# A change to a kernel

A Trainium2 kernel in Tile. Each change is traced through the code before it is run; then its result is given, and at the end why.

## The reference

~~~python
import jax, jax.numpy as jnp
from jax import lax
import numpy as np
D_MODEL = 1024
BATCH = 1
SEQ = 1024
DEPTH = 1
GRID_W = 64
HEAD_DIM = 64
D_MIX = D_MODEL
A_HEADS = 8
A_KV_HEADS = 2
B_HEADS = 8
A_WIDTH = A_HEADS * HEAD_DIM
A_KV_WIDTH = A_KV_HEADS * HEAD_DIM
B_WIDTH = B_HEADS * HEAD_DIM
SPLITS = (A_WIDTH, A_KV_WIDTH, A_KV_WIDTH, A_WIDTH, B_WIDTH, B_WIDTH, B_WIDTH, B_WIDTH)
D_IN = sum(SPLITS)
Q_BLOCK = 128
AXIS_DIM = HEAD_DIM // 2
ROPE_PAIRS = AXIS_DIM // 2
ROPE_THETA = 10000.0
NA_KH = 8
NA_KW = 16
NA_COL_BLOCK = 16
NA_BAND = NA_COL_BLOCK + NA_KW
EPS = 1e-6
kernel_name = "hymba_gqa_axialrope_natten_encoder"
def _rmsnorm(x, gain):
    x32 = x.astype(jnp.float32)
    y = x32 * lax.rsqrt(jnp.mean(x32 * x32, axis=-1, keepdims=True) + EPS)
    return (y * gain.astype(jnp.float32)).astype(x.dtype)
def _axial_rope_tables(seq, dtype):
    t = jnp.arange(seq, dtype=jnp.int32)
    row = (t // GRID_W).astype(jnp.float32)
    col = (t % GRID_W).astype(jnp.float32)
    inv = ROPE_THETA ** (-jnp.arange(ROPE_PAIRS, dtype=jnp.float32) * (2.0 / AXIS_DIM))
    ang_r = row[:, None] * inv[None, :]
    ang_c = col[:, None] * inv[None, :]
    ang = jnp.concatenate([ang_r, ang_r, ang_c, ang_c], axis=-1)
    return jnp.cos(ang)[:, None, :].astype(dtype), jnp.sin(ang)[:, None, :].astype(dtype)
def _rotate_half_axial(x):
    shp = x.shape
    xr = x.reshape(shp[:-1] + (2, 2, ROPE_PAIRS))
    x1 = xr[..., 0, :]
    x2 = xr[..., 1, :]
    return jnp.stack([-x2, x1], axis=-2).reshape(shp)
def _gqa_blocked(q, k, v):
    b, s, h, d = q.shape
    hk = k.shape[2]
    g = h // hk
    nb = s // Q_BLOCK
    qb = q.reshape(b, nb, Q_BLOCK, hk, g, d).transpose(1, 0, 2, 3, 4, 5)
    scale = d ** -0.5
    def block(qi):
        sc = jnp.einsum('bqkgd,bskd->bkgqs', qi, k).astype(jnp.float32) * scale
        p = jax.nn.softmax(sc, axis=-1).astype(v.dtype)
        return jnp.einsum('bkgqs,bskd->bqkgd', p, v)
    o = lax.map(block, qb)
    return o.transpose(1, 0, 2, 3, 4, 5).reshape(b, s, h * d)
def _neighbourhood_attn(q, k, v, rpb):
    b, s, h, d = q.shape
    rows = s // GRID_W
    kh = min(NA_KH, rows)
    n_cb = GRID_W // NA_COL_BLOCK
    qg = q.reshape(b, rows, GRID_W, h, d)
    kg = k.reshape(b, rows, GRID_W, h, d)
    vg = v.reshape(b, rows, GRID_W, h, d)
    c = np.arange(GRID_W)
    col_start = np.clip(c - NA_KW // 2, 0, GRID_W - NA_KW)
    band_start = np.clip(np.arange(n_cb) * NA_COL_BLOCK - NA_KW // 2, 0, GRID_W - NA_BAND)
    band_cols = band_start[:, None] + np.arange(NA_BAND)[None, :]
    qc = c.reshape(n_cb, NA_COL_BLOCK)
    qcs = col_start.reshape(n_cb, NA_COL_BLOCK)
    kc = band_cols[:, None, :]
    col_valid = (kc >= qcs[..., None]) & (kc < qcs[..., None] + NA_KW)
    col_idx = np.clip(kc - qc[..., None] + (NA_KW - 1), 0, 2 * NA_KW - 2)
    rpb_col = rpb[:, :, col_idx]
    mask = jnp.asarray(col_valid[:, :, None, :])
    scale = d ** -0.5
    def row_block(args):
        r, q_row = args
        r0 = jnp.clip(r - kh // 2, 0, rows - kh)
        k_rows = lax.dynamic_slice_in_dim(kg, r0, kh, axis=1)
        v_rows = lax.dynamic_slice_in_dim(vg, r0, kh, axis=1)
        k_band = jnp.take(k_rows, band_cols, axis=2)
        v_band = jnp.take(v_rows, band_cols, axis=2)
        qb = q_row.reshape(b, n_cb, NA_COL_BLOCK, h, d)
        sc = jnp.einsum('bjqhd,bkjchd->bhjqkc', qb, k_band).astype(jnp.float32) * scale
        row_idx = r0 + jnp.arange(kh) - r + (NA_KH - 1)
        bias = rpb_col[:, row_idx].transpose(0, 2, 3, 1, 4)
        sc = jnp.where(mask, sc + bias.astype(jnp.float32), -jnp.inf)
        p = jax.nn.softmax(sc, axis=(-2, -1)).astype(v.dtype)
        o = jnp.einsum('bhjqkc,bkjchd->bjqhd', p, v_band)
        return o.reshape(b, GRID_W, h * d)
    o = lax.map(row_block, (jnp.arange(rows), qg.transpose(1, 0, 2, 3, 4)))
    return o.transpose(1, 0, 2, 3).reshape(b, s, h * d)
def setup_inputs(seed: int = 0) -> dict:
    key = jax.random.key(seed)
    ks = jax.random.split(key, 9)
    x = jax.random.normal(ks[0], (BATCH, SEQ, D_MODEL), jnp.float32)
    norm_gain = 1.0 + 0.02 * jax.random.normal(ks[1], (DEPTH, D_MODEL), jnp.float32)
    w_in = jax.random.normal(ks[2], (DEPTH, D_MODEL, D_IN), jnp.float32) * D_MODEL ** -0.5
    q_norm_a = 1.0 + 0.02 * jax.random.normal(ks[3], (DEPTH, HEAD_DIM), jnp.float32)
    k_norm_a = 1.0 + 0.02 * jax.random.normal(ks[4], (DEPTH, HEAD_DIM), jnp.float32)
    na_rpb = 0.02 * jax.random.normal(ks[5], (DEPTH, B_HEADS, 2 * NA_KH - 1, 2 * NA_KW - 1), jnp.float32)
    w_out = jax.random.normal(ks[6], (DEPTH, D_MIX, D_MODEL), jnp.float32) * D_MIX ** -0.5
    final_norm_gain = 1.0 + 0.02 * jax.random.normal(ks[7], (D_MODEL,), jnp.float32)
    return {"x": x, "norm_gain": norm_gain, "w_in": w_in, "q_norm_a": q_norm_a,
            "k_norm_a": k_norm_a, "na_rpb": na_rpb, "w_out": w_out,
            "final_norm_gain": final_norm_gain}
def reference(x, norm_gain, w_in, q_norm_a, k_norm_a, na_rpb, w_out, final_norm_gain):
    b, s, _ = x.shape
    cos, sin = _axial_rope_tables(s, x.dtype)
    split_at = [int(v) for v in np.cumsum(SPLITS)[:-1]]
    for l in range(DEPTH):
        h = _rmsnorm(x, norm_gain[l])
        proj = h @ w_in[l]
        q_a, k_a, v_a, g_a, q_b, k_b, v_b, g_b = jnp.split(proj, split_at, axis=-1)
        q_a = _rmsnorm(q_a.reshape(b, s, A_HEADS, HEAD_DIM), q_norm_a[l])
        k_a = _rmsnorm(k_a.reshape(b, s, A_KV_HEADS, HEAD_DIM), k_norm_a[l])
        q_a = q_a * cos + _rotate_half_axial(q_a) * sin
        k_a = k_a * cos + _rotate_half_axial(k_a) * sin
        v_a = v_a.reshape(b, s, A_KV_HEADS, HEAD_DIM)
        o_a = _gqa_blocked(q_a, k_a, v_a) * jax.nn.silu(g_a)
        o_b = _neighbourhood_attn(q_b.reshape(b, s, B_HEADS, HEAD_DIM),
                                  k_b.reshape(b, s, B_HEADS, HEAD_DIM),
                                  v_b.reshape(b, s, B_HEADS, HEAD_DIM), na_rpb[l])
        o_b = o_b * jax.nn.silu(g_b)
        mixed = jnp.concatenate([o_a, o_b], axis=-1)
        x = x + mixed @ w_out[l]
    return _rmsnorm(x, final_norm_gain)
_drawn_inputs = setup_inputs
def setup_inputs(seed=0):
    import zlib
    import numpy as np
    out = dict(_drawn_inputs(seed))
    spreads = {}
    factors = {'norm_gain': 8.0,
     'q_norm_a': 8.0,
     'k_norm_a': 8.0,
     'na_rpb': 34.614,
     'final_norm_gain': 8.194}
    for name, (base, spread) in spreads.items():
        noise = np.random.default_rng([zlib.crc32(name.encode()), seed]).standard_normal(out[name].shape)
        drawn = base * np.exp(spread * noise) if base else spread * noise
        out[name] = __import__('jax').numpy.asarray(drawn.astype(out[name].dtype))
    for name, factor in factors.items():
        out[name] = (out[name] * factor).astype(out[name].dtype)
    return out
~~~

## The kernel

This version passes the check below.

~~~python
from contextlib import ExitStack
import numpy as np
import concourse.bass as bass
import concourse.tile as tile
from concourse import mybir
from concourse._compat import with_exitstack
F32 = mybir.dt.float32
F16 = mybir.dt.float16
BF16 = mybir.dt.bfloat16
AF = mybir.ActivationFunctionType
OP = mybir.AluOpType
AX = mybir.AxisListType
PSUM = bass.MemoryType.PSUM
P = 128
KC = 8
NU = 8
GC = 256
NH = 8
D = 64
NX = 4
SKEW_A, SKEW_B = 4, 5
FILL_A = [(4, 4.2), (7, 3.4)]
FILL_A_END = 3
FILL_B = [(12, 3.4), (24, 3), (2, 2.5)]
FILL_B_END = 3
SPLIT_AT = (26, 27, 29, 31, 39, 55, 56)
PREP = {2: 4, 3: 0, 4: 2, 12: 0, 13: 0}
NEG = -1.0e38
EPS = 1e-6
LN_P = 14.0 * float(np.log(2.0))
AREA = 34816
SLOTS = {"both": (16384, 2048, 4), "qc": (24576, 2048, 2), "stg1": (28672, 2048, 3), "stg": (16384, 2048, 4),
         "t": (0, 1536, 5), "ptb": (7680, 1536, 5), "ob": (15360, 1024, 1), "th": (22528, 10240, 2), "y": (22528, 2048, 1),
         "p32": (AREA + 14336, 1536, 2)}
BIAS = {(0, 0): ("ar", 16384), (0, 1): ("rq", 8192), (1, 0): 0, (1, 1): 1}
KVA, QA, QB, KB, VB, GA, GB = 0, 1, 3, 5, 7, 11, 9
ROW0 = [min(max(r - 4, 0), 8) for r in range(16)]
class Flow:
    def __init__(self):
        self.slot = 0
        self.due = {}
        self.queue = []
        self.credit = 0.0
    def at(self, delay, pos, fn, *a):
        self.due.setdefault((self.slot + delay, pos), []).append((fn, a))
    def run(self, pos):
        for fn, a in self.due.pop((self.slot, pos), []):
            fn(*a)
    def add(self, *gens):
        self.queue += gens
    def fill(self, n):
        self.credit += n
        while self.credit >= 1.0 and self.queue:
            try:
                next(self.queue[0])
                self.credit -= 1.0
            except StopIteration:
                self.queue.pop(0)
        if not self.queue:
            self.credit = 0.0
    def step(self, n, first=None, second=None, last=None):
        self.run("pre")
        if first:
            first()
        self.run("mid")
        if second:
            second()
        self.run("post")
        self.fill(n)
        if last:
            last()
        self.run("end")
        self.slot += 1
@with_exitstack
def kernel_body(ctx: ExitStack, tc: tile.TileContext, x: bass.AP, w: bass.AP, wo: bass.AP,
                              gain_in: bass.AP, gain_out: bass.AP, qk_gain: bass.AP, rpb: bass.AP,
                              rope: bass.AP, colmask: bass.AP, headmask: bass.AP, out: bass.AP):
    nc = tc.nc
    act, dve, pool, pe, sp = nc.scalar, nc.vector, nc.gpsimd, nc.tensor, nc.sync
    one = ctx.enter_context(tc.tile_pool(name="one", bufs=1))
    wraw = ctx.enter_context(tc.tile_pool(name="wraw", bufs=2))
    whl = ctx.enter_context(tc.tile_pool(name="whl", bufs=2))
    tiny = ctx.enter_context(tc.tile_pool(name="tiny", bufs=8))
    ps_s = ctx.enter_context(tc.tile_pool(name="ps_s", bufs=2, space=PSUM))
    ps_v = ctx.enter_context(tc.tile_pool(name="ps_v", bufs=2, space=PSUM))
    ps_p = ctx.enter_context(tc.tile_pool(name="ps_p", bufs=2, space=PSUM))
    ctx.enter_context(tc.manual_schedule(engines={pe.engine}))
    fl = Flow()
    at = fl.at
    def dap(t, off, ap):
        return bass.AP(tensor=t.tensor, offset=t.offset + off, ap=ap)
    def rows_of(t, u, width, off, n):
        return dap(t, 8 * u * width + off, [[64 * width, 16], [width, 8], [1, n]])
    ar = one.tile([P, 17, 512], F32, name="ar").rearrange("p a b -> p (a b)")
    rq = one.tile([P, 9, 512], F32, name="rq").rearrange("p a b -> p (a b)")
    def carve(store, off, shape, dt):
        n = 4 if dt == F32 else 2
        t = store[:, off // 4:off // 4 + int(np.prod(shape)) * n // 4]
        t = t if n == 4 else t.bitcast(dt)
        if len(shape) == 1:
            return t
        names = "abcdef"[:len(shape)]
        return t.rearrange(f"p ({' '.join(names)}) -> p {' '.join(names)}", **dict(zip(names, shape)))
    def area(off, shape, dt):
        return carve(ar, off, shape, dt)
    turn = {}
    def slot(kind, shape, dt):
        off, size, n = SLOTS[kind]
        k = turn[kind] = turn.get(kind, -1) + 1
        off += k % n * size
        return area(off, shape[1:], dt) if off < AREA else carve(rq, off - AREA, shape[1:], dt)
    def w4(i, shape, dt, name):
        if i >= 4:
            return area((i - 4) * 4096, shape[1:], dt)
        return one.tile(shape, dt, tag=f"w{i}", name=name)
    def r6(i, shape, dt, name):
        if i >= 2:
            return carve(rq, (i - 2) * 6144, shape[1:], dt)
        return one.tile(shape, dt, tag=f"r{i}", name=name)
    def tn(name, n=1, tag="t"):
        return tiny.tile([P, n], F32, tag=tag, name=name)
    raw, wp, late, x2 = {}, {}, {}, {}
    def load_w(g):
        raw[g] = wraw.tile([P, KC, GC], F32, tag="raw", name=f"raw{g}")
        if g in gate:
            pool.tensor_copy(raw[g][:, 0, :1], xr[gate[g]][:, 1:])
        pool.dma_start(raw[g], w[g] if g < 13 else wo[g - 13])
    xts, gate = [], {}
    ones = area(0, [P], F32)[:1]
    grow = one.tile([P, 1024], F32, tag="gain", name="gain_i")[:1]
    gain = ps_s.tile([P, 1024], F32, tag="s", name="gain_p")
    dve.memset(ones, 1.0)
    mh = one.tile([P, NU], F32, name="mh")
    pool.memset(mh, -0.5)
    qkg = one.tile([P, 4, D], F32, name="qkg")
    def load_x(u):
        xts.append(w4(u % NX, [P, 1024], F32, f"x{u}"))
        (act if u == 0 else sp).dma_start(xts[u], rows_of(x, u, 1024, 0, 1024))
    sp.dma_start(grow, dap(gain_in, 0, [[1024, 1], [1, 1024]]))
    load_x(0)
    for c in range(2):
        cs = slice(c * 512, (c + 1) * 512)
        pe.matmul(gain[:, cs], ones, grow[:, cs], start=True, stop=True)
    raw[0] = wraw.tile([P, KC, GC], F32, tag="raw", name="raw0")
    for i in range(2):
        sp.dma_start(raw[0][:, 4 * i:4 * i + 4], w[0, :, 4 * i:4 * i + 4])
    load_x(1)
    raw[1] = wraw.tile([P, KC, GC], F32, tag="raw", name="raw1")
    def load_w1(*cs):
        for i in cs:
            sp.dma_start(raw[1][:, 2 * i:2 * i + 2], w[1, :, 2 * i:2 * i + 2])
    load_w1(*range(2))
    sm = one.tile([P, 96], F32, name="sm")
    S_, RC, EC = 0, 17, 34
    GX, GXI, GQ, GK, SCA = 51, 52, 53, 54, 55
    SCB, NSB, FB, VF = 56, 58, 60, 62
    G2 = 70
    NSA, SHA = 80, 81
    def col(i, n=1):
        return sm[:, i:i + n]
    def scale_gain():
        dve.tensor_reduce(out=col(GXI), in_=gain, axis=AX.X, op=OP.max, apply_absolute_value=True)
        dve.tensor_scalar(col(GXI), col(GXI), 1e-30, 2.0 ** -10, op0=OP.max, op1=OP.mult)
        dve.reciprocal(col(GX), col(GXI))
    tabs = one.tile([P, 4, NU, D], F32, tag="klo", name="tabs")
    def tables_in():
        sp.dma_start(qkg, dap(qk_gain, 0, [[0, P], [D, 4], [1, D]]))
        for k in range(2):
            sp.dma_start(tabs[:, k], rope[k])
    def tables():
        for k, dst in ((0, GQ), (2, GK)):
            dve.tensor_reduce(out=col(dst), in_=qkg[:, k, :], axis=AX.X, op=OP.max, apply_absolute_value=True)
            dve.tensor_scalar(col(dst), col(dst), 1e-30, 2.0 ** -12, op0=OP.max, op1=OP.mult)
        dve.tensor_tensor(col(SCA), col(GQ), col(GK), op=OP.mult)
        dve.tensor_scalar(col(SCA), col(SCA), 0.125, None, op0=OP.mult)
        dve.tensor_scalar(col(NSA), col(SCA), -1.0, None, op0=OP.mult)
        dve.tensor_scalar(col(SHA), col(SCA), 1e-30, -1.0 / LN_P, op0=OP.max, op1=OP.mult)
        dve.reciprocal(col(SHA), col(SHA))
        for dst in (GQ, GK):
            dve.reciprocal(col(dst), col(dst))
        for k in range(4):
            dve.tensor_scalar(qkg[:, k, :], qkg[:, k, :], col(GQ if k < 2 else GK), None, op0=OP.mult)
    def scale_tab(k):
        pool.tensor_tensor(tabs[:, k], tabs[:, k % 2], qkg[:, k:k + 1, :].to_broadcast([P, NU, D]), op=OP.mult)
    hT = [one.tile([P, KC, 1024], F16, tag=f"hT{i}", name=f"hT{i}") for i in range(2)]
    xhl, xr = {}, {}
    def x_sq(u, e):
        xhl[u] = one.tile([P, 2, 1024], F16, tag=f"m{u % 4}", name=f"xhl{u}")
        xr[u] = tn(f"xs{u}", 2, "xs")
        junk = xhl[u][:, 0].bitcast(BF16)
        if e is act:
            act.activation(junk, xts[u], AF.Square, accum_out=xr[u][:, :1])
        else:
            dve.tensor_tensor_reduce(out=junk, in0=xts[u], in1=xts[u], scale=1.0, scalar=0.0, op0=OP.mult,
                                     op1=OP.add, accum_out=xr[u][:, :1])
    def x_rs(u):
        t = xr[u]
        dve.tensor_scalar(t[:, :1], t[:, :1], 1.0 / 1024, EPS, op0=OP.mult, op1=OP.add)
        pool.tensor_tensor(t[:, 1:], t[:, :1], mh[:, :1], op=OP.pow)
        pool.tensor_tensor(t[:, 1:], t[:, 1:], col(GX), op=OP.mult)
    def x_y(u):
        dve.scalar_tensor_tensor(xts[u], xts[u], xr[u][:, 1:], gain, op0=OP.mult, op1=OP.mult)
        act.activation(xhl[u][:, 0], xts[u], AF.Copy)
        x_t(u, 0)
    def x_lo(u, e):
        e.tensor_tensor(xhl[u][:, 1], xts[u], xhl[u][:, 0], op=OP.subtract)
        x_t(u, 1)
    def x_t(u, i):
        sp.dma_start_transpose(hT[i][:, :, u * P:(u + 1) * P], xhl[u][:, i])
    ahead = []
    def proj_tile(name):
        return ahead.pop(0) if ahead else ps_p.tile([P, 2, GC], F32, tag="pj", name=name)
    wss = {}
    def prep_a(g):
        if g < 15:
            t = whl.tile([P, 2, KC, GC], F16, tag="whl", name=f"whl{g}")
        else:
            if g == 15:
                late["w"] = one.tile([P, 2, 2, KC, GC], F16, tag="hT0", name="whl15")
            t = late["w"][:, g - 15]
        wp[g] = (t[:, 0], t[:, 1])
        wss[g] = tn(f"wss{g}", 1, "ws")
        if g:
            act.activation(wp[g][0].bitcast(BF16), raw[g], AF.Square, accum_out=wss[g])
            return
        late["half"] = tn("wssh", 1, "ws")
        act.activation(wp[g][0][:, :4].bitcast(BF16), raw[g][:, :4], AF.Square, accum_out=late["half"])
    def prep_a2(g):
        dve.tensor_tensor_reduce(out=wp[g][0][:, 4:].bitcast(BF16), in0=raw[g][:, 4:], in1=raw[g][:, 4:], scale=1.0,
                                 scalar=late["half"], op0=OP.mult, op1=OP.add, accum_out=wss[g])
    def prep_b(g):
        pt = ahead.append(proj_tile(f"wt{g}")) or ahead[-1]
        top = [a.bitcast(BF16)[:, 1:2] for a in (mh[:, :1], wss[g])]
        pe.matmul(pt[:, 0, :1], top[0].to_broadcast([P, P]), top[1], start=True, stop=True)
        dve.tensor_scalar(wss[g], pt[:, 0, :1], -2.0 ** -27, 1e-30, op0=OP.mult, op1=OP.add)
        pool.tensor_tensor(col(S_ + g), wss[g], mh[:, :1], op=OP.pow)
    def prep_c(g):
        for i in range(0, KC, KC // 2):
            s = slice(i, i + KC // 2)
            act.activation(wp[g][0][:, s], raw[g][:, s], AF.Copy, scale=col(S_ + g))
    def prep_d(g):
        ready.add(g)
        n = KC if g == 0 else KC // 2
        for i in range(0, KC, n):
            s = slice(i, i + n)
            dve.scalar_tensor_tensor(wp[g][1][:, s], raw[g][:, s], col(S_ + g), wp[g][0][:, s], op0=OP.mult, op1=OP.subtract)
        if g > 1:
            prep_e(g)
        if g > 14:
            t = wraw.tile([P, 2, 1024], F32, tag="raw", name=f"x2{g}")
            for i in range(2):
                x2[2 * g - 26 + i] = t[:, i]
                load_x2(2 * g - 26 + i)
    ready = set()
    def prep_e(g):
        dve.reciprocal(col(RC + g), col(S_ + g))
        if g < 13:
            dve.tensor_scalar(col(RC + g), col(RC + g), col(GXI), None, op0=OP.mult)
        if g in (KVA, QA, QA + 1):
            t = col(EC + g)
            dve.reciprocal(t, col(RC + g))
            dve.tensor_tensor(t, t, t, op=OP.mult)
            dve.tensor_scalar(t, t, EPS, None, op0=OP.mult)
        if g >= GB and g < 13:
            dve.tensor_scalar(col(G2 + g - GB), col(RC + g), 0.5, None, op0=OP.mult)
        if g == KB + 1:
            fin_scales()
        if g == GB + 1:
            vfac()
    pend = []
    def prep(g):
        d = PREP.get(g, 1)
        at(d + 1, "pre", prep_a, g)
        at(d + 2, "mid", pend.append, g)
    def sums_now():
        while pend:
            g = pend.pop(0)
            prep_b(g)
            at(1, "pre", prep_c, g)
            at(1, "post", prep_d, g)
            if g + 2 < 17:
                at(2, "pre", load_w, g + 2)
    def fin_scales():
        for hh in range(2):
            t = col(SCB + hh)
            dve.tensor_tensor(t, col(RC + QB + hh), col(RC + KB + hh), op=OP.mult)
            dve.tensor_scalar(t, t, 2.0 ** 28 / 8, None, op0=OP.mult)
            dve.tensor_scalar(col(NSB + hh), t, -1.0, None, op0=OP.mult)
        dve.reciprocal(col(FB, 2), col(SCB, 2))
    def vfac():
        for hh in range(2):
            t = tn(f"vf{hh}", 1, "ws")
            dve.tensor_tensor(t, col(RC + VB + hh), col(G2 + hh), op=OP.mult)
            dve.tensor_scalar(col(VF + 4 * hh, 4), t.to_broadcast([P, 4]), 2.0 ** 14, None, op0=OP.mult)
    def chunks(ops, n, then=None):
        for i in range(0, len(ops), n):
            for o in ops[i:i + n]:
                pe.matmul(*o[0], **o[1])
            if i + n >= len(ops):
                (then or sums_now)()
            elif 2 * i + 2 * n == len(ops) == 24 and n == 3:
                sums_now()
            yield
    def proj_pair(g, up, lhs, evac):
        pt = proj_tile(f"pj{g}_{up}")
        assert g in ready
        hi, lo = wp[g]
        trips = ((0, hi), (0, lo), (1, hi))
        if (g, up) in ((KVA, 0), (QA, 0)):
            seq = [(k, a, b) for a, b in ((0, hi), (1, hi), (0, lo)) for k in range(KC)]
        else:
            seq = [(k, a, b) for k in range(KC) for a, b in trips]
        for i in range(2):
            ops = [((pt[:, i], lhs(a, k, 2 * up + i), b[:, k]), dict(start=n == 0, stop=n == 23))
                   for n, (k, a, b) in enumerate(seq)]
            yield from chunks(ops, 6, (lambda: evac(pt)) if i else None)
    def from_h(a, k, u):
        return hT[a][:, k, u * P:(u + 1) * P]
    kTa = r6(0, [P, NU, 3, P], F16, "kTa")
    va = r6(1, [P, NU, 2, 2, D], F16, "va")
    qTa = [carve(rq, 8192 * i, [NU, 4, P], F16) for i in range(2)]
    klo1 = carve(rq, 16384, [NU, P], F16)
    def norm_rope(g, up, src, nh, kq, done):
        n = 2 * nh
        s3 = src.rearrange("p a (h d) -> p a h d", d=D)
        if g == KVA:
            both = slot("both", [P, 2, 2, nh, D], F32)
        else:
            both = w4((0, 1, 8, 9)[up] if g == QA + 1 else 4 + up, [P, 2, 2, nh, D], F32, f"qn{g}_{up}")
        qn, t2 = both[:, 0], both[:, 1]
        sq = t2
        t = tiny.tile([P, 2, NU], F32, tag="t8", bufs=4, name=f"nt{g}_{up}")
        def a():
            act.activation(qn, s3, AF.Copy)
            act.activation(sq, s3, AF.Square)
        def b():
            dve.tensor_reduce(out=t[:, 0, :n], in_=sq.rearrange("p a h d -> p (a h) d"), axis=AX.X, op=OP.add)
            dve.tensor_scalar(t[:, 0, :n], t[:, 0, :n], 1.0 / D, col(EC + g), op0=OP.mult, op1=OP.add)
            pool.tensor_tensor(t[:, 1, :n], t[:, 0, :n], mh[:, :n], op=OP.pow)
        def c():
            rs = t[:, 1, :n].rearrange("p (a h) -> p a h", a=2)[:, :, :, None].to_broadcast([P, 2, nh, D])
            dve.tensor_tensor(qn, qn, rs, op=OP.mult)
            C = tabs[:, 2 * kq, 2 * up:2 * up + 2, None, :].to_broadcast([P, 2, nh, D])
            Sn = tabs[:, 2 * kq + 1, 2 * up:2 * up + 2, None, :].to_broadcast([P, 2, nh, D])
            for a0, b0 in ((0, 32), (32, 0)):
                pool.tensor_tensor(t2[:, :, :, a0:a0 + 32], qn[:, :, :, b0:b0 + 32], Sn[:, :, :, a0:a0 + 32],
                                   op=OP.mult)
            qc = slot("qc", [P, 2, nh, D], F32)
            dve.tensor_tensor(qc, qn, C, op=OP.mult)
            pool.tensor_tensor(qn, qc, t2, op=OP.add)
        at(1, "pre", a)
        at(1, "mid", b)
        at(1, "post", c)
        done(qn)
    def qa_gen(hh, up):
        def evac(pt):
            g = QA + hh
            stg = slot("stg1", [P, 2, 4, P], F16)
            a, b = (0, D) if hh == 0 else (D, 0)
            def fin(q):
                at(2, "pre", lambda: act.activation(stg[:, :, :, a:a + D], q, AF.Copy))
                at(2, "mid", lambda: dve.tensor_tensor(stg[:, :, :, b:b + D], q, stg[:, :, :, a:a + D], op=OP.subtract))
                def tr():
                    sp.dma_start_transpose(qTa[hh][:, 2 * up:2 * up + 2].rearrange("p i h t -> p (i h) t"),
                                           stg.rearrange("p i a b -> p (i a b)"))
                at(2, "post", tr)
            norm_rope(g, up, pt, 4, 0, fin)
        yield from proj_pair(QA + hh, up, from_h, evac)
    def kva_gen(up):
        def evac(pt):
            both = slot("stg1", [P, 8, P], F16)
            stg, stg_l = both[:, :6].rearrange("p (i a) b -> p i a b", a=3), both[:, 6:]
            vs = pt[:, :, P:].rearrange("p a (h d) -> p a h d", d=D)
            at(1, "pre", lambda: act.activation(va[:, 2 * up:2 * up + 2, :, 0, :], vs, AF.Copy, scale=2.0 ** -14))
            def vlo():
                for i in range(2):
                    dve.scalar_tensor_tensor(va[:, 2 * up + i, :, 1, :], vs[:, i], 2.0 ** -14,
                                             va[:, 2 * up + i, :, 0, :], op0=OP.mult, op1=OP.subtract)
            at(1, "mid", vlo)
            def fin(k):
                def hi():
                    act.activation(stg[:, :, :2, :D], k, AF.Copy)
                    act.activation(stg[:, :, :2, D:], k, AF.Copy)
                at(2, "pre", hi)
                def lo():
                    for h, to in ((0, stg[:, :, 2]), (1, stg_l)):
                        dve.tensor_tensor(to.rearrange("p i (e d) -> p i e d", d=D),
                                          k[:, :, h, None, :].to_broadcast([P, 2, 2, D]),
                                          stg[:, :, h].rearrange("p i (e d) -> p i e d", d=D), op=OP.subtract)
                at(2, "mid", lo)
                def tr():
                    sp.dma_start_transpose(kTa[:, 2 * up:2 * up + 2].rearrange("p i a t -> p (i a) t"),
                                           both[:, :6].rearrange("p a b -> p (a b)"))
                    sp.dma_start_transpose(klo1[:, 2 * up:2 * up + 2], stg_l.rearrange("p a b -> p (a b)"))
                at(2, "post", tr)
            norm_rope(KVA, up, pt[:, :, :P], 2, 1, fin)
        yield from proj_pair(KVA, up, from_h, evac)
    qTb = [[one.tile([P, 4, 4, P], F16, tag=f"q{i}{R}", name=f"qTb{i}{R}") for R in range(2)] for i in range(2)]
    khh = one.tile([P, NH, 1024], F16, tag="khh", name="khh")
    def qb_gen(hh, up):
        def evac(pt):
            stg = slot("stg", [P, 2, 2, 2, 2, D], F16)
            p4 = pt.rearrange("p a (h e d) -> p a h e d", e=2, d=D)
            def hi():
                for e in range(2):
                    act.activation(stg[:, :, :, e, e, :], p4[:, :, :, e, :], AF.Copy, scale=2.0 ** -14)
            def lo():
                for e in range(2):
                    for i in range(2):
                        dve.scalar_tensor_tensor(stg[:, i, :, e, 1 - e, :], p4[:, i, :, e, :], 2.0 ** -14,
                                                 stg[:, i, :, e, e, :], op0=OP.mult, op1=OP.subtract)
                j = 2 * up % 4
                sp.dma_start_transpose(qTb[hh][up // 2][:, j:j + 2].rearrange("p j h t -> p (j h) t"),
                                       stg.rearrange("p i a b c d -> p (i a b c d)"))
            at(1, "pre", hi)
            at(1, "mid", lo)
        yield from proj_pair(QB + hh, up, from_h, evac)
    khs = {}
    def kb_gen(hh, pr, R):
        if "klo" not in late:
            late["klo"] = one.tile([P, 4, 1024], F16, tag="klo", name="klo")
        klo = late["klo"]
        hi, lo = wp[KB + hh]
        pt = proj_tile(f"kb{hh}_{pr}_{R}").rearrange("p a b -> p (a b)")
        ops = []
        for k in range(KC):
            for a, b in ((0, hi), (1, hi), (0, lo)):
                ops.append(((pt, b[:, k, pr * P:(pr + 1) * P], hT[a][:, k, R * 512:(R + 1) * 512]),
                            dict(start=len(ops) == 0, stop=len(ops) == 23)))
        def evac():
            if R == 0:
                khs[0] = slot("stg", [P, 1024], F16)
            kt = khs[0]
            cs = slice(R * 512, (R + 1) * 512)
            pp = 2 * hh + pr
            at(1, "pre", lambda: act.activation(kt[:, cs], pt, AF.Copy, scale=2.0 ** -14))
            at(1, "mid", lambda: dve.scalar_tensor_tensor(klo[:, pp, cs], pt, 2.0 ** -14, kt[:, cs],
                                                          op0=OP.mult, op1=OP.subtract))
            if R == 1:
                def cp():
                    for e in range(2):
                        for half in range(2):
                            sp.dma_start(khh[half * D:(half + 1) * D, 2 * pp + e], kt[e * D:(e + 1) * D])
                at(1, "post", cp)
        yield from chunks(ops, 3, evac)
    vb = [carve(rq, 0, [NU, 4, 2, D], F16), area(24576, [NU, 4, 2, D], F16)]
    def vb_gen(hh, up):
        def evac(pt):
            v = vb[hh][:, 2 * up:2 * up + 2]
            p4 = pt.rearrange("p a (h d) -> p a h d", d=D)
            at(1, "pre", lambda: act.activation(v[:, :, :, 0, :], p4, AF.Copy, scale=2.0 ** -14))
            def lo():
                for i in range(2):
                    dve.scalar_tensor_tensor(v[:, i, :, 1, :], p4[:, i], 2.0 ** -14, v[:, i, :, 0, :],
                                             op0=OP.mult, op1=OP.subtract)
            at(1, "mid", lo)
        yield from proj_pair(VB + hh, up, from_h, evac)
    mixA, mixB = {}, {}
    def g_gen(g, up, mix, cols, isb):
        def evac(pt):
            th = slot("th", [P, 2, GC], F32)
            at(1, "pre", lambda: act.activation(th, pt, AF.Tanh, scale=col(G2 + g - GB)))
            m = mix[up][:, :, cols]
            def mul():
                if isb:
                    dve.scalar_tensor_tensor(m, th, 1.0, pt, op0=OP.add, op1=OP.mult)
                    ready.add((up, cols.start))
                    return
                dve.scalar_tensor_tensor(th, th, 1.0, pt, op0=OP.add, op1=OP.mult)
                dve.scalar_tensor_tensor(m, th, col(G2 + g - GB), m, op0=OP.mult, op1=OP.mult)
                ready.add(("a", up, cols.start))
            at(1, "mid", mul)
            if g == GA + 1 and up == 3:
                at(1, "post", alloc_x2)
        yield from proj_pair(g, up, from_h, evac)
    def group(g, gens):
        def first(gen):
            prep(g + 1)
            yield from gen
        return [first(gens[0]) if g < 16 else gens[0], *gens[1:]]
    pv, sums, pts, hls = {}, {}, {}, {}
    def a_qk(i, hh, u, h):
        s = ps_s.tile([P, 1024], F32, tag="s", name=f"s{hh}_{u}_{h}")
        q = qTa[hh][:, u, h]
        for c in range(2):
            pe.matmul(s[:, c * 512:(c + 1) * 512], q, kTa[:, 4 * c:4 * c + 4, hh], start=True, stop=False)
        for c in range(2):
            pe.matmul(s[:, c * 512:(c + 1) * 512], q, klo1[:, 4 * c:4 * c + 4] if hh else kTa[:, 4 * c:4 * c + 4, 2],
                      start=False, stop=True)
        if h == 0:
            sums[hh, u] = tn(f"sum{hh}_{u}", 4, "sum")
        nm = tn(f"nm{hh}_{u}_{h}")
        hl = w4(2 + i % 3, [P, 2, 1024], F16, f"p{hh}_{u}_{h}")
        p32 = w4(i % 2, [P, 1024], F32, f"p32{hh}_{u}_{h}")
        dve.tensor_tensor_reduce(out=p32, in0=s, in1=col(SHA).to_broadcast([P, 1024]), scale=col(NSA), scalar=3e38,
                                 op0=OP.add, op1=OP.min, accum_out=nm)
        act.activation(hl[:, 0], s, AF.Exp, bias=nm, scale=col(SCA))
        act.activation(p32, s, AF.Exp, bias=nm, scale=col(SCA), accum_out=sums[hh, u][:, h:h + 1])
        hls[hh, u, h] = (hl, p32)
    def a_lo(i, hh, u, h):
        hl, p32 = hls.pop((hh, u, h))
        dve.tensor_tensor(hl[:, 1], p32, hl[:, 0], op=OP.subtract)
        if i % 4 == 3:
            pt = one.tile([P, 16, P], F16, tag="gain", name=f"pt{hh}_{u}_{h}")
        else:
            pt = w4(5 + i % 4, [P, 16, P], F16, "pt")
        sp.dma_start_transpose(pt, hl.rearrange("p a b -> p (a b)"))
        pts[hh, u, h] = pt
    def a_pv(i, hh, u, h):
        if h == 0:
            pv[hh, u] = ps_v.tile([P, 512], F32, tag="pv", name=f"pv{hh}_{u}")[:, :4 * D].rearrange("p (h d) -> p h d", d=D)
        o = pv[hh, u][:, h]
        pt = pts.pop((hh, u, h))
        for kt in range(8):
            pe.matmul(o, pt[:, kt], va[:, kt, hh, 0], start=kt == 0, stop=False)
            pe.matmul(o, pt[:, kt], va[:, kt, hh, 1], start=False, stop=False)
            pe.matmul(o, pt[:, 8 + kt], va[:, kt, hh, 0], start=False, stop=kt == 7)
        if h == 3:
            def evac():
                sm4 = sums[hh, u]
                dve.reciprocal(sm4, sm4)
                dve.tensor_scalar(sm4, sm4, col(RC + KVA), 2.0 ** 14, op0=OP.mult, op1=OP.mult)
                m = mixA[u // 2][:, u % 2, hh * GC:(hh + 1) * GC].rearrange("p (h d) -> p h d", d=D)
                dve.tensor_tensor(m, pv[hh, u], sm4[:, :, None].to_broadcast([P, 4, D]), op=OP.mult)
            at(1, "mid", evac)
    bias = {}
    masks = (colmask, headmask)
    def load_bias(ty, hh):
        to = BIAS[ty, hh]
        b = bias[ty, hh] = (r6(to, [P, 4, 384], F32, f"bias{hh}") if isinstance(to, int) else
                            carve({"ar": ar, "rq": rq}[to[0]], to[1], [4, 384], F32))
        m = slot("th", [P, 384], F32)
        sp.dma_start(b, rpb[hh])
        sp.dma_start(m, masks[ty])
        dve.scalar_tensor_tensor(b, b, col(FB + hh), m[:, None, :].to_broadcast([P, 4, 384]), op0=OP.mult, op1=OP.add)
    def keys(u):
        a = max(u - 1, 0)
        return a, min(u + 1, NU - 1) - a + 1
    banks = []
    def bank(kind):
        if not banks:
            two = [ps_s.tile([P, 2, 512], F32, tag="s", name=f"sb{i}") for i in range(2)]
            banks.extend(t[:, i] for t in two for i in range(2))
            banks.extend(ps_v.tile([P, 512], F32, tag="pv", name=f"pvb{i}") for i in range(2))
        k = turn[kind] = turn.get(kind, -1) + 1
        return banks[k % 3 if kind == "sb" else 3 + k % 3]
    def b_qk(i, u, h):
        hh, h4i = divmod(h, 4)
        a, n = keys(u)
        w = n * P
        ks = slice(a * P, a * P + w)
        s = bank("sb")[:, :w]
        q = qTb[hh][u // 4][:, u % 4, h4i]
        r0 = (h % 2) * D
        pe.matmul(s, q, khh[:, h, ks], start=True, stop=False)
        pe.matmul(s, q[r0:r0 + D], late["klo"][r0:r0 + D, h // 2, ks], start=False, stop=True)
        if h == 0:
            sums["b", u] = tn(f"sumb{u}", NH, "sumb")
        t, p32 = slot("t", [P, w], F32), slot("p32", [P, w], F32)
        hl = t.bitcast(F16).rearrange("p (a b) -> p a b", a=2)
        b = bias[int(0 < u < NU - 1), hh][:, h4i, (a - u + 1) * P:(a - u + 1 + n) * P]
        mx = tn(f"mx{u}_{h}")
        dve.tensor_tensor_reduce(out=t, in0=s, in1=b, scale=1.0, scalar=-3e38,
                                 op0=OP.add, op1=OP.max, accum_out=mx)
        dve.tensor_scalar(mx, mx, col(NSB + hh), LN_P, op0=OP.mult, op1=OP.add)
        act.activation(p32, t, AF.Exp, bias=mx, scale=col(SCB + hh), accum_out=sums["b", u][:, h:h + 1])
        act.activation(hl[:, 0], t, AF.Exp, bias=mx, scale=col(SCB + hh))
        hls["b", u, h] = (hl, p32)
    def b_lo(i, u, h):
        hl, t = hls.pop(("b", u, h))
        dve.tensor_tensor(hl[:, 1], t, hl[:, 0], op=OP.subtract)
        pt = slot("ptb", [P, 2 * keys(u)[1], P], F16)
        sp.dma_start_transpose(pt, hl.rearrange("p a b -> p (a b)"))
        pts["b", u, h] = pt
    def b_pv(i, u, h):
        hh = h // 4
        a, n = keys(u)
        if h % 4 == 0:
            pv["b", u, hh] = bank("pvb")[:, :4 * D].rearrange("p (h d) -> p h d", d=D)
        o = pv["b", u, hh][:, h % 4]
        pt = pts.pop(("b", u, h))
        for c in range(n):
            pe.matmul(o, pt[:, c], vb[hh][:, a + c, h % 4, 0], start=c == 0, stop=False)
            pe.matmul(o, pt[:, c], vb[hh][:, a + c, h % 4, 1], start=False, stop=False)
            pe.matmul(o, pt[:, n + c], vb[hh][:, a + c, h % 4, 0], start=False, stop=c == n - 1)
        if h % 4 == 3:
            def evac():
                assert (u // 2, hh * GC) in ready
                s4 = sums["b", u][:, 4 * hh:4 * hh + 4]
                dve.reciprocal(s4, s4)
                dve.tensor_tensor(s4, s4, col(VF + 4 * hh, 4), op=OP.mult)
                ot = slot("ob", [P, 4, D], F32)
                dve.tensor_tensor(ot, pv["b", u, hh], s4[:, :, None].to_broadcast([P, 4, D]), op=OP.mult)
                m = mixB[u // 2][:, u % 2, hh * GC:(hh + 1) * GC].rearrange("p (h d) -> p h d", d=D)
                pool.tensor_tensor(m, m, ot, op=OP.mult)
                ready.add(("b", u, hh))
            at(1, "mid", evac)
    mT, rws, osp = {}, {}, {}
    def mixed(u):
        return mixA[u // 2][:, u % 2], mixB[u // 2][:, u % 2]
    def os_a(u):
        assert all({("b", u, c), ("a", u // 2, c * GC)} <= ready for c in range(2))
        t = rws[u] = tn(f"os{u}", 4, "os")
        hl = one.tile([P, 2, 1024], F16, tag=f"q{u % 2}0", name=f"mhl{u}")
        osp[u] = [hl[:, 0], hl[:, 1]]
        for i, m in enumerate(mixed(u)):
            act.activation(osp[u][0][:, i * 512:(i + 1) * 512].bitcast(BF16), m, AF.Square, accum_out=t[:, i:i + 1])
        dve.tensor_tensor(t[:, 0:1], t[:, 0:1], t[:, 1:2], op=OP.add)
        dve.tensor_scalar(t[:, 0:1], t[:, 0:1], 2.0 ** -30, 1e-36, op0=OP.mult, op1=OP.add)
        pool.tensor_tensor(t[:, 2:3], t[:, 0:1], mh[:, :1], op=OP.pow)
    def os_b(u):
        t, (hi, lo) = rws[u], osp[u]
        for i, m in enumerate(mixed(u)):
            act.activation(hi[:, i * 512:(i + 1) * 512], m, AF.Copy, scale=t[:, 2:3])
        dve.reciprocal(t[:, 3:4], t[:, 2:3])
        for i, m in enumerate(mixed(u)):
            c = slice(i * 512, (i + 1) * 512)
            dve.scalar_tensor_tensor(lo[:, c], m, t[:, 2:3], hi[:, c], op0=OP.mult, op1=OP.subtract)
    def os_c(u):
        mT[u] = [m.bitcast(F16).rearrange("p (a b) -> p a b", b=P) for m in mixed(u)]
        for k in range(2):
            sp.dma_start_transpose(mT[u][k], osp[u][k])
    def alloc_x2():
        c = one.tile([P, 4, 1024], F32, tag="hT1", name="x2b")
        for u in range(4):
            x2[u] = c[:, u]
        load_x2(0)
        load_x2(1)
    def more_x2():
        for u in (2, 3):
            pool.tensor_copy(x2[u][:, :1], x2[1][:, :1])
            load_x2(u)
    def load_x2(u):
        pool.dma_start(x2[u], rows_of(x, u, 1024, 0, 1024))
    def out_gen(jobs, done=()):
        pt = proj_tile(f"po{jobs[0][0]}_{jobs[0][1]}")
        rw = tn(f"rw{jobs[0][0]}_{jobs[0][1]}", 2, "rw")
        def add():
            for i, (u, g) in enumerate(jobs):
                cs = slice((g - 13) * GC, (g - 12) * GC)
                dve.scalar_tensor_tensor(x2[u][:, cs], pt[:, i], rw[:, i:i + 1], x2[u][:, cs], op0=OP.mult, op1=OP.add)
        def then():
            at(1, "mid", add)
            if jobs[-1] == (1, 13):
                at(1, "post", more_x2)
            for u, h in done:
                at(1, "post", fin_a, u, h)
                if h:
                    at(1, "post", fin_b, u)
        for i, (u, g) in enumerate(jobs):
            dve.tensor_tensor(rw[:, i:i + 1], rws[u][:, 3:4], col(RC + g), op=OP.mult)
            assert g in ready
            hi, lo = wp[g]
            seq = [(mT[u][a][:, k], b[:, k]) for k in range(KC) for a, b in ((0, hi), (0, lo), (1, hi))]
            yield from chunks([((pt[:, i], l, r), dict(start=n == 0, stop=n == 23))
                               for n, (l, r) in enumerate(seq)], 6, then if i == len(jobs) - 1 else None)
    fts = {}
    def fin_a(u, h):
        if h == 0:
            fts[u] = (tn(f"of{u}", 4, "of"), slot("y", [P, 2, 512], BF16))
        t, y = fts[u]
        act.activation(y[:, h], x2[u][:, h * 512:(h + 1) * 512], AF.Square, accum_out=t[:, h:h + 1])
    def fin_b(u):
        t = fts[u][0]
        dve.tensor_tensor(t[:, 2:3], t[:, 0:1], t[:, 1:2], op=OP.add)
        dve.tensor_scalar(t[:, 2:3], t[:, 2:3], 1.0 / 1024, EPS, op0=OP.mult, op1=OP.add)
        pool.tensor_tensor(t[:, 3:], t[:, 2:3], mh[:, :1], op=OP.pow)
        for h in range(2):
            cs = slice(h * 512, (h + 1) * 512)
            dve.scalar_tensor_tensor(x2[u][:, cs], x2[u][:, cs], t[:, 3:], gout[:, cs], op0=OP.mult, op1=OP.mult)
            (act if u == 7 and h else sp).dma_start(rows_of(out, u, 1024, h * 512, 512), x2[u][:, cs])
    UP = range(4)
    PAIR = 8.0
    with tc.manual_schedule(engines={act.engine, dve.engine, pool.engine, sp.engine}):
        x_sq(0, act)
        scale_gain()
        prep_a(0)
        load_w1(2, 3)
        x_rs(0)
        x_y(0)
        prep_a2(0)
        prep_b(0)
        x_sq(1, act)
        prep_c(0)
        x_rs(1)
        load_x(2)
        x_lo(0, dve)
        x_y(1)
        load_x(3)
        prep_a(1)
        x_lo(1, pool)
        prep_d(0)
        tables_in()
        x_sq(2, act)
        load_x(4)
        x_rs(2)
        load_x(5)
        prep_e(0)
        x_sq(3, act)
        x_y(2)
        x_rs(3)
    k, q = [kva_gen(up) for up in UP], group(1, [qa_gen(0, up) for up in UP])
    fl.add(k[0], q[0], k[1], q[1], k[2], k[3], q[2], q[3], *group(2, [qa_gen(1, up) for up in UP]))
    fl.step(PAIR)
    prep_b(1)
    prep_c(1)
    x_y(3)
    x_lo(3, dve)
    x_sq(4, act)
    tables()
    scale_tab(2)
    x_rs(4)
    x_y(4)
    x_lo(4, dve)
    x_lo(2, dve)
    x_sq(5, act)
    x_rs(5)
    load_x(6)
    scale_tab(0)
    x_y(5)
    prep_d(1)
    x_sq(6, act)
    x_lo(5, dve)
    x_rs(6)
    x_y(6)
    x_lo(6, dve)
    load_x(7)
    scale_tab(3)
    x_sq(7, dve)
    prep_e(1)
    gate[2] = 6
    scale_tab(1)
    x_rs(7)
    x_y(7)
    load_w(2)
    gate[3] = 5
    x_lo(7, dve)
    load_w(3)
    for p in range(11):
        fl.step(PAIR)
    fl.add(*group(3, [qb_gen(0, up) for up in UP]))
    fl.add(*group(4, [qb_gen(1, up) for up in UP]))
    fl.add(*group(5, [kb_gen(0, pr, R) for pr in range(2) for R in range(2)]))
    fl.add(*group(6, [kb_gen(1, pr, R) for pr in range(2) for R in range(2)]))
    def bias_gen():
        at(8, "pre", load_bias, 0, 0)
        return
        yield
    fl.add(bias_gen())
    fl.add(*group(7, [vb_gen(0, up) for up in UP]))
    fl.add(*group(8, [vb_gen(1, up) for up in UP]))
    for up in UP:
        mixA[up] = one.tile([P, 2, 512], F32, tag=f"m{up}", name=f"mA{up}")
    def run_units(units, skew, qk, lo, pvf, n, hooks=None, drain=True):
        m = len(units)
        for i in range(m + (skew if drain else 0)):
            first = (lambda: qk(i, *units[i])) if i < m else None
            second = (lambda: lo(i - 1, *units[i - 1])) if 1 <= i <= m else None
            last = (lambda: pvf(i - skew, *units[i - skew])) if i >= skew else None
            if hooks:
                hooks(i)
            fl.step(n(i), first, second, last)
    ua = [(hh, u, h) for hh in range(2) for u in range(NU) for h in range(4)]
    def rates(head, rest):
        per = [r for n, r in head for _ in range(n)]
        return lambda i: per[i] if i < len(per) else rest
    n_head = sum(n for n, _ in FILL_A)
    mid = (6 * 32 - sum(n * r for n, r in FILL_A) - FILL_A_END * SKEW_A) / (64 - n_head) + 0.02
    run_units(ua, SKEW_A, a_qk, a_lo, a_pv, rates(FILL_A + [(64 - n_head, mid)], FILL_A_END))
    fl.fill(1000)
    gout = one.tile([P, 1024], F32, tag="gain", name="gain_o")
    sp.dma_start(gout, dap(gain_out, 0, [[0, P], [1, 1024]]))
    for up in UP:
        mixB[up] = w4(up, [P, 2, 512], F32, f"mB{up}")
    fl.add(*group(9, [g_gen(9, up, mixB, slice(0, GC), True) for up in UP]))
    fl.add(*group(10, [g_gen(10, up, mixB, slice(GC, 512), True) for up in UP]))
    ga = [[g_gen(GA + i, up, mixA, slice(i * GC, i * GC + GC), False) for up in UP] for i in range(2)]
    fl.add(*group(11, ga[0][:2]), *ga[1][:2], *ga[0][2:], *group(12, ga[1][2:]))
    ub = [(u, h) for u in range(NU) for h in range(NH)]
    def hooks(i):
        for k, (ty, hh) in enumerate(((0, 1), (1, 0), (1, 1))):
            if i == k:
                load_bias(ty, hh)
    for g in range(13, 17):
        fl.add(*group(g, [out_gen([(2 * up, g), (2 * up + 1, g)],
                                  [(2 * up + i, (g - 14) // 2) for i in range(2)] if g % 2 == 0 else ())
                          for up in range(2)]))
    def out_row(u):
        last = ([out_gen([(u, 15), (u, 16)], [(u, 1)])] if u < NU - 1 else
                [out_gen([(u, 15)]), out_gen([(u, 16)], [(u, 1)])])
        return out_gen([(u, 13), (u, 14)], [(u, 0)]), *last
    def hooks2(i):
        hooks(i)
        for u, k in enumerate(SPLIT_AT):
            if i - SKEW_B == k:
                at(1, "post", os_a, u)
                at(2, "pre", os_b, u)
                at(3, "pre", os_c, u)
    fl.add(*out_row(4))
    run_units(ub, SKEW_B, b_qk, b_lo, b_pv, rates(FILL_B, FILL_B_END), hooks2)
    fl.step(0)
    os_a(7)
    os_b(7)
    while fl.queue:
        fl.step(PAIR)
    os_c(7)
    for u in range(5, NU):
        fl.add(*out_row(u))
        while fl.queue:
            fl.step(PAIR)
    for _ in range(3):
        fl.step(0)
def _columns():
    perm = np.array([a * 32 + h * 16 + i for h in range(2) for a in range(2) for i in range(16)])
    qa = np.concatenate([h * 64 + perm for h in range(8)])
    ka = 512 + np.concatenate([h * 64 + perm for h in range(2)])
    va = np.arange(640, 768)
    seg = lambda a: np.arange(a, a + 512)
    cols = np.concatenate([ka, va, qa, seg(1280), seg(1792), seg(2304), seg(2816), seg(768)])
    return cols, perm
def _shape_tables():
    t = np.arange(1024)
    inv = (10000.0 ** (-np.arange(16, dtype=np.float32) * np.float32(2.0 / 32))).astype(np.float32)
    ang = np.concatenate([(t // 64).astype(np.float32)[:, None] * inv, (t % 64).astype(np.float32)[:, None] * inv], 1)
    c, s = np.cos(ang).astype(np.float32), np.sin(ang).astype(np.float32)
    cos = np.concatenate([c, c], 1)
    sin = np.concatenate([-s, s], 1)
    order = t.reshape(16, 8, 8).transpose(1, 0, 2).reshape(8, 128)
    rope = np.stack([a[order].transpose(1, 0, 2) for a in (cos, sin)])
    r0 = np.array(ROW0)
    kr = np.arange(16)
    rows = (kr[None] >= r0[:, None]) & (kr[None] < r0[:, None] + 8)
    c, k24 = np.arange(8), np.arange(24)
    inner = (k24[None] >= c[:, None]) & (k24[None] < c[:, None] + 16)
    cm = np.stack([rows[:, None, None, :, None] & m.reshape(1, 8, 3, 1, 8) for m in (np.ones((8, 24), bool), inner)], axis=2)
    return np.ascontiguousarray(rope, dtype=np.float32), np.where(cm, 0.0, NEG).astype(np.float32).reshape(128, 768)
def _spread_bias(rpb):
    dr = np.clip(np.arange(16)[None] - np.arange(16)[:, None] + 7, 0, 14)
    dc = (np.arange(24)[None] - np.arange(8)[:, None] + 7).reshape(8, 3, 8)
    b = rpb[:, dr[:, None, None, :, None], dc[None, :, :, None, :]]
    return b.reshape(2, 4, 128, 384).transpose(0, 2, 1, 3)
def _layout(x, norm_gain, w_in, q_norm_a, k_norm_a, na_rpb, w_out, final_norm_gain):
    cols, perm = _columns()
    rope, cm = _shape_tables()
    swap = np.concatenate([perm[32:], perm[:32]])
    w = np.asarray(w_in)[0][:, cols].reshape(8, 128, 13, 256).transpose(2, 1, 0, 3)
    wo = np.asarray(w_out)[0].reshape(8, 128, 4, 256).transpose(2, 1, 0, 3)
    q, k = np.asarray(q_norm_a)[0], np.asarray(k_norm_a)[0]
    return {
        "x": np.asarray(x)[0], "w": w, "wo": wo, "gain_in": np.asarray(norm_gain)[0],
        "gain_out": np.asarray(final_norm_gain), "qk_gain": np.stack([q[perm], q[swap], k[perm], k[swap]]),
        "rpb": _spread_bias(np.asarray(na_rpb)[0]), "rope": rope, "colmask": cm[:, :384], "headmask": cm[:, 384:],
    }
_INS = ["x", "w", "wo", "gain_in", "gain_out", "qk_gain", "rpb", "rope", "colmask", "headmask"]
_OUTS = [((1, 1024, 1024), "float32")]
def kernel(**inputs):
    import concourse.bacc as _bacc
    import concourse.tile as _tile
    from concourse import mybir as _mybir
    from concourse.bass_utils import run_bass_kernel_spmd as _run
    laid = _layout(**inputs)
    nc = _bacc.Bacc("TRN2", target_bir_lowering=False, num_devices=1)
    arrays, args = {}, []
    for name in _INS:
        a = np.ascontiguousarray(laid[name])
        arrays[f"in_{name}_dram"] = a
        args.append(nc.dram_tensor(f"in_{name}_dram", a.shape, _mybir.dt.from_np(a.dtype), kind="ExternalInput").ap())
    for i, (shape, dtype) in enumerate(_OUTS):
        dt = _mybir.dt.from_np(np.dtype(dtype))
        args.append(nc.dram_tensor(f"out_{i}_dram", shape, dt, kind="ExternalOutput").ap())
    args[-1] = args[-1][0]
    with _tile.TileContext(nc, schedule_with_timeline_sim=True) as tc:
        kernel_body(tc, *args)
    r = _run(nc, [arrays], core_ids=[0])
    return r.results[0]["out_0_dram"]
~~~

## The check

Each version is built for the chip and then run in the instruction-level simulator with its race detector on. The run must end, and the outputs must be finite and agree with the reference within bounds. A version can fail by a data race, a semaphore race, a deadlock, NaN or inf, wrong values, a read of memory that it has not written, or a refusal by the build. The simulator fills memory that was never written with NaN and refuses most reads of bytes that still belong to an earlier tile. Tile gives a tile its slot at its first write; tiles of one tag take their slots in the order in which the code first writes them, while other ready work may be reordered; a deadlock over slots is found when the kernel is built.

## Change 1, to the kernel above

~~~diff
--- before.py
+++ after.py
@@ -29,10 +29,11 @@
 EPS = 1e-6
 LN_P = 14.0 * float(np.log(2.0))
 AREA = 34816
-SLOTS = {"both": (16384, 2048, 4), "qc": (24576, 2048, 2), "stg1": (28672, 2048, 3), "stg": (16384, 2048, 4),
-         "t": (0, 1536, 5), "ptb": (7680, 1536, 5), "ob": (15360, 1024, 1), "th": (22528, 10240, 2), "y": (22528, 2048, 1),
+RING = 5
+SLOTS = {"both": (16384, 2048, 4), "qc": (24576, 2048, 2), "stg1": (28672, 2048, 3), "stg": (18432, 2048, 3),
+         "t": (0, 1536, 5), "ptb": (7680, 1536, 5), "ob": (15360, 1024, 1), "th": (16384, 16384, 2), "y": (16384, 2048, 1),
          "p32": (AREA + 14336, 1536, 2)}
-BIAS = {(0, 0): ("ar", 16384), (0, 1): ("rq", 8192), (1, 0): 0, (1, 1): 1}
+BIAS = {(0, 0): ("ar", 18432), (0, 1): ("rq", 8192), (1, 0): 0, (1, 1): 1}
 KVA, QA, QB, KB, VB, GA, GB = 0, 1, 3, 5, 7, 11, 9
 ROW0 = [min(max(r - 4, 0), 8) for r in range(16)]
 class Flow:
@@ -91,7 +92,7 @@
         return bass.AP(tensor=t.tensor, offset=t.offset + off, ap=ap)
     def rows_of(t, u, width, off, n):
         return dap(t, 8 * u * width + off, [[64 * width, 16], [width, 8], [1, n]])
-    ar = one.tile([P, 17, 512], F32, name="ar").rearrange("p a b -> p (a b)")
+    ar = one.tile([P, 25, 512], F32, name="ar").rearrange("p a b -> p (a b)")
     rq = one.tile([P, 9, 512], F32, name="rq").rearrange("p a b -> p (a b)")
     def carve(store, off, shape, dt):
         n = 4 if dt == F32 else 2
@@ -102,7 +103,7 @@
         names = "abcdef"[:len(shape)]
         return t.rearrange(f"p ({' '.join(names)}) -> p {' '.join(names)}", **dict(zip(names, shape)))
     def area(off, shape, dt):
-        return carve(ar, off, shape, dt)
+        return carve(ar, off + 16384, shape, dt)
     turn = {}
     def slot(kind, shape, dt):
         off, size, n = SLOTS[kind]
@@ -110,9 +111,7 @@
         off += k % n * size
         return area(off, shape[1:], dt) if off < AREA else carve(rq, off - AREA, shape[1:], dt)
     def w4(i, shape, dt, name):
-        if i >= 4:
-            return area((i - 4) * 4096, shape[1:], dt)
-        return one.tile(shape, dt, tag=f"w{i}", name=name)
+        return carve(ar, i * 4096, shape[1:], dt)
     def r6(i, shape, dt, name):
         if i >= 2:
             return carve(rq, (i - 2) * 6144, shape[1:], dt)
@@ -490,12 +489,12 @@
         if h == 0:
             sums[hh, u] = tn(f"sum{hh}_{u}", 4, "sum")
         nm = tn(f"nm{hh}_{u}_{h}")
-        hl = w4(2 + i % 3, [P, 2, 1024], F16, f"p{hh}_{u}_{h}")
-        p32 = w4(i % 2, [P, 1024], F32, f"p32{hh}_{u}_{h}")
-        dve.tensor_tensor_reduce(out=p32, in0=s, in1=col(SHA).to_broadcast([P, 1024]), scale=col(NSA), scalar=3e38,
-                                 op0=OP.add, op1=OP.min, accum_out=nm)
-        act.activation(hl[:, 0], s, AF.Exp, bias=nm, scale=col(SCA))
+        o = 4096 * (i % RING)
+        hl, p32 = carve(ar, o, [2, 1024], F16), carve(ar, o + 2048, [1024], F32)
+        dve.tensor_tensor_reduce(out=hl[:, 1].bitcast(BF16), in0=s, in1=col(SHA).to_broadcast([P, 1024]), scale=col(NSA),
+                                 scalar=3e38, op0=OP.add, op1=OP.min, accum_out=nm)
         act.activation(p32, s, AF.Exp, bias=nm, scale=col(SCA), accum_out=sums[hh, u][:, h:h + 1])
+        act.activation(hl[:, 0], p32, AF.Copy)
         hls[hh, u, h] = (hl, p32)
     def a_lo(i, hh, u, h):
         hl, p32 = hls.pop((hh, u, h))
@@ -503,7 +502,7 @@
         if i % 4 == 3:
             pt = one.tile([P, 16, P], F16, tag="gain", name=f"pt{hh}_{u}_{h}")
         else:
-            pt = w4(5 + i % 4, [P, 16, P], F16, "pt")
+            pt = carve(ar, 4096 * RING + 2048 + 4096 * (i % 4), [16, P], F16)
         sp.dma_start_transpose(pt, hl.rearrange("p a b -> p (a b)"))
         pts[hh, u, h] = pt
     def a_pv(i, hh, u, h):
@@ -527,8 +526,10 @@
     masks = (colmask, headmask)
     def load_bias(ty, hh):
         to = BIAS[ty, hh]
+        if not bias:
+            turn["th"] = 0
         b = bias[ty, hh] = (r6(to, [P, 4, 384], F32, f"bias{hh}") if isinstance(to, int) else
-                            carve({"ar": ar, "rq": rq}[to[0]], to[1], [4, 384], F32))
+                            (area(to[1], [4, 384], F32) if to[0] == "ar" else carve(rq, to[1], [4, 384], F32)))
         m = slot("th", [P, 384], F32)
         sp.dma_start(b, rpb[hh])
         sp.dma_start(m, masks[ty])
~~~

### Trace

1. The diff, hunk by hunk.
- Constants: `RING = 5`. `stg` goes from four slots at 16384 to three at 18432. `th` goes to 16384 with stride 16384, `y` to 16384, and bias (0,0) to 18432.
- `ar` grows from 17 to 25 rows of 2048 B, so 34816 B becomes 51200 B.
- `area` adds 16384 to each offset.
- `w4` drops the tags w0..w3 and carves `ar` at `i * 4096`.
- `a_qk`: `hl` and `p32` come from a ring in `ar`; the reduce's junk output goes to `hl[:, 1]` as BF16; one Exp becomes a Copy from `p32`.
- `a_lo`: `pt` is carved from `ar` at `4096 * RING + 2048 + 4096 * (i % 4)`.
- `load_bias`: resets `turn["th"]` once, and the "ar" case goes through `area`.

2. Space. The four w tags held 4 x 4096 = 16384 B, and `ar` grows by 51200 - 34816 = 16384 B. The sum is unchanged.

3. Does `w4` with i >= 4 still name the same place relative to `area`? Before, it was `area((i - 4) * 4096)`. Now `area` would give (i - 4) * 4096 + 16384 = i * 4096, which is exactly `carve(ar, i * 4096, ...)`. The x tiles, i = 0..3, sit at 0..16384. Ordering between `load_x(4)` and readers of x0 now rests on byte overlap inside one tile, which Tile's access history tracks. Closed by the arithmetic.

4. Slots around `stg`, `th` and bias, in area offsets. `stg` covers 18432..24576. `th` slot 0 is 16384..18432 and slot 1 is 32768..34816, below `AREA`. `vb[1]` is 24576..32768. Bias (0,0) needs 4 x 384 x 4 = 6144 B, so 18432..24576. None of these overlap, apart from bias over old `stg`, whose readers are earlier in program order. The largest end, 34816 + 16384 = 51200, is the end of `ar`.

5. `turn["th"] = 0` at the first load makes `slot` take k = 1, offset 32768, for the first mask. That load falls in phase A, while `pt` slots occupy `ar` 22528..34816, that is area 6144..18432. Slot 0 of `th` would have overlapped i % 4 == 2; slot 1 does not. The later loads take k = 2, 3, 4, after the A units are emitted. This reset is sound.

6. The ring in `a_qk`, in bytes: `o = 4096 * (i % RING)`.
- `hl[:, 0]` covers o..o+2048.
- `hl[:, 1]` covers o+2048..o+4096.
- `p32 = carve(ar, o + 2048, [1024], F32)` is 4096 B, so o+2048..o+6144.
For i = 0, `p32` is 2048..6144. For i = 1, `hl[:, 0]` is 4096..6144. The back half of `p32` of unit 0 (keys 512..1023) is the hi half of unit 1. The same holds for i % 5 = 0, 1, 2, 3. For i % 5 = 4, `p32` is 18432..22528, whose tail lies before `pt` at 22528 and touches no ring slot.

7. Is `p32` of unit i - 1 consumed before unit i writes its `hl[:, 0]`? The consumer is `dve.tensor_tensor(hl[:, 1], p32, hl[:, 0], op=OP.subtract)` in `a_lo`. `run_units` sets `first` to `qk(i, *units[i])` and `second` to `lo(i - 1, *units[i - 1])`. `Flow.step` calls `first()`, then `self.run("mid")`, then `second()`.
Step i = 0: qk(0) writes p32 at 2048..6144 and hi at 0..2048; no lo.
Step i = 1: qk(1) writes junk at 6144..8192, p32 at 6144..10240, then `act.activation(hl[:, 0], p32, AF.Copy)` writes 4096..6144. Only after that is lo(0) emitted, reading 2048..6144.
So lo(0) comes after the overwrite in program order. Tile derives a read-after-write edge from the Copy to the subtract, so every schedule puts the overwrite first. Nothing races; the data is simply wrong.
Middle trip i = 33 (slot 3): hi at 12288..14336; unit 32 (slot 2) has p32 at 10240..14336. Same clobber. Last pair, 62 in slot 2 and 63 in slot 3: same again.

8. Does the in-place subtract itself matter? It writes F16 element k at byte 2k over F32 input at byte 4k, so an ascending pass writes behind its reads. The Trainium skill's VectorE page says `tensor_tensor` has no two-port mode, so the split halves that break overlapping copies do not arise. This part holds.

9. What value does lo(0) compute for keys 512..1023? Each F32 word there is two F16 probabilities of unit 1, the odd key's in the upper half. The reduce takes the minimum of `NSA * (s + SHA)`, which is LN_P - SCA * max, so each row's peak probability is 2^14. F16 16384 is 0x7400; as the upper half of an F32 it reads 0x7400xxxx, about 4e31. Already F16 8.0, 0x4800, reads as 131072, beyond F16's 65504. Any odd key of the back half with probability of 8 or more therefore makes the subtract overflow its F16 output to infinity. The threshold is 1/2048 of the row peak; over 1024 rows and many heads such keys certainly occur.

10. Follow it on. `hl[:, 1]` is transposed into `pt[:, 8:]`, and `pe.matmul(o, pt[:, 8 + kt], va[:, kt, hh, 0], ...)` multiplies infinity by v of both signs, giving inf or NaN in `pv`. `evac` scales that into `mixA`; the gate multiplies it, `os_a` squares it, and the output rows become non-finite. If a cast clamped instead, values would still be grossly wrong.

11. Remaining places. Reuse of a ring slot: p32 of unit i touches hi of unit i - 4, whose transpose was emitted at step i - 3, so a tracked write-after-read covers it. The BF16 junk is overwritten by `p32` before any read. `mixB` at `ar` 0..16384 is written after the A units in program order.

12. Weighing. Layout, bias and slots hold up. The one fault is certain on every schedule: qk(i) overwrites the back half of `p32` of unit i - 1 before lo(i - 1) reads it. No race or cycle is met on the way. Overflow to infinity should show first; finite wrong values are the lesser possibility.

Verdict before the run: it produces NaN or inf (chance of passing: 4 in 100).

### Result

The version produced NaN or inf.

~~~text
NonfiniteError: ar_78 has 100 nonfinite elements, 0.03814697265625%
~~~

## Trying a fix

Steps 6, 7 and 9 found it. `ar_78` is `ar`; 100 elements at 0.03814697265625% imply 262144, likely one 128 x 2048 `hl` or `pt` view. Consecutive units can be given ring slots that are not neighbours; stepping by two supplies this within the same bytes.

~~~diff
--- before.py
+++ after.py
@@ -490,5 +490,5 @@
             sums[hh, u] = tn(f"sum{hh}_{u}", 4, "sum")
         nm = tn(f"nm{hh}_{u}_{h}")
-        o = 4096 * (i % RING)
+        o = 4096 * (2 * i % RING)
         hl, p32 = carve(ar, o, [2, 1024], F16), carve(ar, o + 2048, [1024], F32)
         dve.tensor_tensor_reduce(out=hl[:, 1].bitcast(BF16), in0=s, in1=col(SHA).to_broadcast([P, 1024]), scale=col(NSA),
~~~

Slots now run 0, 2, 4, 1, 3. The tail of `p32` of unit i meets only the hi half of unit i - 2, whose transpose was emitted one step earlier, or unit i + 3, which comes after the subtract. The last slot still ends at 22528. The new write-after-read waits follow program order, so a cycle is unlikely; a later fault in phase B, perhaps hidden by the early stop, is the main remaining risk. Chance of passing: 88 in 100.

The patched version passed the check.

The run confirms that alternating slots ends the non-finite values and that no hidden phase B fault trips the check; the patched version was not run on a chip. The patch cures the fault and keeps the change whole. It gives up some slack: the `p32` Exp may have to wait for unit i - 2's transpose, where it was unit i - 4's. The printed code shows no other place to mend.

## Why change 1 failed

`Flow.step` calls `first()` before `second()`, and Tile orders accesses to shared bytes by program order. A span that reaches into the next unit's slot is therefore lost before its reader, without any race. In the passing kernel, `hl` used `w4(2 + i % 3, ...)` and `p32` used `w4(i % 2, ...)`, which do not overlap. By the code's order a chip would also compute a corrupt low half (not run).

The trace in hindsight. The forecast was right, and by the real cause. Step 7 decided it, on the byte ranges of step 6.

Step 9 is false in "Any odd key of the back half". The overwritten 2048 B hold unit 1's whole `hl[:, 0]`, 1024 F16 values, so any odd key from 0 to 1023 can overflow the subtract. Its 8.0 and 131072 recount correctly, and 8.0 is 1/2048 of 2^14, but that is a level that suffices and not the threshold: F16 7.5, 0x4780, already reads as at least 65536 and overflows where the hi value subtracted is small.

The result settles the doubt of steps 10 and 12 between infinity and a clamp: non-finite elements appeared. Step 10's path through `pv` and `os_a` was not run if the stop came at the transpose, as is likely. The patched version keeps the layout of steps 2 to 5 and the in-place subtract of step 8. The reuse distance of step 11 changes: the tail of `p32` now meets the hi half of unit i - 2, not i - 4.

To carry over. When a buffer is packed into a ring with a stride shorter than its span, list the bytes it shares with the next slot, then check in emission order that the old unit's last read comes before the new unit's first write there.
